# A change to a kernel

A Trainium2 kernel in raw Bass. Each change is traced through the code before it is run; then its result is given, and at the end why.

## The inputs

From the reference program:

~~~python
D_MODEL = 1024
BATCH = 1
SEQ = 256
DEPTH = 2
GRID_W = 64
CTX_LEN = 256
HEAD_DIM = 64
MIX_W = D_MODEL
Q_BLOCK = 128
ROPE_THETA = 10000.0
DIFF_HEADS = MIX_W // 2 // (2 * HEAD_DIM)
DIFF_QK = DIFF_HEADS * 2 * HEAD_DIM
DIFF_V = DIFF_HEADS * 2 * HEAD_DIM
GQA_HEADS = MIX_W // 2 // HEAD_DIM
GQA_KV_HEADS = max(1, GQA_HEADS // 4)
GQA_GROUP = GQA_HEADS // GQA_KV_HEADS
GQA_Q = GQA_HEADS * HEAD_DIM
GQA_KV_W = GQA_KV_HEADS * HEAD_DIM
AB_Q = DIFF_QK + GQA_Q
AB_KV = DIFF_QK + DIFF_V + 2 * GQA_KV_W
AB_OUT = DIFF_V + GQA_Q
WINDOW = 128
WIN_HEADS = MIX_W // 2 // HEAD_DIM
WIN_KV_HEADS = max(1, WIN_HEADS // 4)
WIN_GROUP = WIN_HEADS // WIN_KV_HEADS
WIN_Q = WIN_HEADS * HEAD_DIM
WIN_KV_W = WIN_KV_HEADS * HEAD_DIM
NA_HEADS = MIX_W // 2 // HEAD_DIM
NA_W = NA_HEADS * HEAD_DIM
NA_ROWS_MAX = 8
NA_COLS = 16
CD_Q = WIN_Q + NA_W
CD_KV = 2 * WIN_KV_W + 2 * NA_W
CD_OUT = WIN_Q + NA_W
N_GROUPS = 4
EXPERTS_PER_GROUP = 8
TOP_K_IN_GROUP = 2
MOE_BLOCK = 128
def setup_inputs(seed=0):
    out = dict(first_inputs(seed))
    for name, value in second_inputs(seed + 1).items():
        if name != "x":
            out[name + "_2"] = value
    return out
def setup_inputs(seed=0):
    import zlib
    import numpy as np
    out = dict(_drawn_inputs(seed))
    spreads = {}
    factors = {'mod_b': 5.454,
     'diff_lambda': 7.594,
     'diff_subln_g': 52.28,
     'gqa_qk_g': 63.425,
     'cd_w_out': 4.265,
     'win_sink': 40.815,
     'na_rpb': 51.881,
     'moe_b_group': 64.0,
     'moe_b_router': 54.472,
     'attn_sinks_2': 8.0}
    for name, (base, spread) in spreads.items():
        noise = np.random.default_rng([zlib.crc32(name.encode()), seed]).standard_normal(out[name].shape)
        drawn = base * np.exp(spread * noise) if base else spread * noise
        out[name] = jnp.asarray(drawn.astype(out[name].dtype))
    for name, factor in factors.items():
        out[name] = (out[name] * factor).astype(out[name].dtype)
    return out
~~~

## The kernel

This version passes the check below. Parts that the changes do not touch are left out, as marked.

~~~python
from contextlib import ExitStack
import numpy as np
import concourse.bass as bass
from concourse import mybir
ALU = mybir.AluOpType
ACT = mybir.ActivationFunctionType
AX = mybir.AxisListType
F32 = mybir.dt.float32
I32 = mybir.dt.int32
U32 = mybir.dt.uint32
P = 128
D = 1024
KC = D // P
TS = 256
HD = 64
DEPTH = 2
NE = 32
CAP = 64
FH = 512
RING = 6
NBLK = 48
FFN = 2816
FC = FFN // P
ALPHA = (2.0 * DEPTH) ** 0.25
SCALE = HD ** -0.5
NEG = -1e30
LAM_INIT = 0.2
CONSTS = {}
def build_consts():
    parts, at = [], 0
    def add(name, a):
        nonlocal at
        a = np.asarray(a, np.float32).reshape(P, -1)
        CONSTS[name] = (at, a.shape[1])
        parts.append(a)
        at += a.shape[1]
    p = np.arange(P)
    add("ident", np.eye(P))
    add("ones", np.ones((P, P)))
    add("mean_d", np.full((P, P), 1.0 / D))
    add("minus_mean_d", np.full((P, P), -1.0 / D))
    add("mean_p", np.full((P, P), 1.0 / P))
    add("mean_h", (p[:, None] // HD == p[None, :] // HD) / HD)
    add("before", p[:, None] < p[None, :])
    other = np.where(p % HD < HD // 2, p + HD // 2, p - HD // 2)
    add("swap", p[:, None] == other[None, :])
    t = np.arange(TS)
    inv = 10000.0 ** (-np.arange(HD // 4, dtype=np.float32) / np.float32(HD // 4))
    inv = inv.astype(np.float32)
    ang = np.concatenate([(t // 64).astype(np.float32)[:, None] * inv, (t % 64).astype(np.float32)[:, None] * inv], -1)
    cos, sin = np.cos(ang).T, np.sin(ang).T
    add("cos", np.tile(cos, (4, 1)))
    add("sin", np.concatenate([-sin, sin, -sin, sin], 0))
    q = (np.arange(2)[None, :] * P + p[:, None])[:, :, None]
    k = np.arange(TS)[None, None, :]
    col0 = np.clip(q % 64 - 8, 0, 48)
    add("iota", np.tile(np.arange(CAP), (P, 1)))
    add("pick_side", (p[:, None] % 32 == np.arange(2)[None, :]))
    add("place", np.tile(np.arange(34), (P, 1)))
    add("place_after", np.tile(np.arange(-1, 34), (P, 1)))
    add("falling", np.tile([4, 3, 2, 1], (P, 1)))
    add("filled", np.tile(np.arange(8) * CAP, (P, 1)))
    add("expert", p[:, None])
    add("both_halves", (p[:, None] % 64 == np.arange(36)[None, :]))
    add("eps_ln", np.full((P, 1), 1e-5))
    add("eps_rms", np.full((P, 1), 1e-6))
    add("near", np.where(np.abs(q - k) <= 128, 0.0, NEG))
    add("nbhd", np.where((k % 64 >= col0) & (k % 64 < col0 + 16), 0.0, NEG))
    add("swa", np.where((q - k >= 0) & (q - k < 128), k - q, NEG))
    add("causal", np.where(q - k >= 0, k - q, NEG))
    return np.ascontiguousarray(np.concatenate(parts, 1))
CONST_ARRAY = build_consts()
def program(nc, A, out):
    stack = ExitStack()
    with stack:
        def sb(name, shape, dt=F32):
            return stack.enter_context(nc.sbuf_tensor(name, shape, dt))
        sems = {}
        def sem(name):
            if name not in sems:
                sems[name] = stack.enter_context(nc.semaphore(name))
            return sems[name]
        def dram(name, shape, dt=F32):
            return nc.dram_tensor(name, shape, dt, kind="Internal").ap()
        NT = NE + 2
        ring = sb("ring", [P, RING, 4096])
        h = sb("h", [P, 2, KC, TS])
        a = sb("a", [P, 2, KC, TS])
        W = sb("W", [P, 15872])
        cst = sb("cst", [P, CONST_ARRAY.shape[1]])
        mods = sb("mods", [P, DEPTH, 6 * KC, 2])
        modb = sb("modb", [P, DEPTH, 6 * KC])
        lng = sb("lng", [P, 4, KC])
        lnb = sb("lnb", [P, 4, KC])
        lng2 = sb("lng2", [P, 4, KC])
        lnb2 = sb("lnb2", [P, 4, KC])
# ... lines 97 to 111 left out
        PS = stack.enter_context(nc.psum_tensor("PS", [P, 8, 512], F32))
        Xd = dram("slot_in_dram", [(NBLK + 13) * CAP, D])
        Yd = dram("slot_out_dram", [(NBLK + 10) * CAP, D])
        Bd = dram("rpb_dram", [7, 8, 64, 64])
        def C(name):
            o, n = CONSTS[name]
            return cst[:, o:o + n]
        def CR(name, n):
            return C(name).rearrange("p (t k) -> p t k", t=n)
        ident = C("ident")
        def carve(at, *shape):
            n = int(np.prod(shape))
            v = W[:, at:at + n]
            names = "abcd"[:len(shape)]
            if len(shape) > 1:
                v = v.rearrange(f"p ({' '.join(names)}) -> p {' '.join(names)}",
                                **{names[i]: shape[i] for i in range(len(shape) - 1)})
            return v
        tiles = []
        def cols(name, w, n0, n=512):
            tiles.append((name, lambda r, n=n: r[:, 0:KC * n].rearrange("p (c n) -> p c n", c=KC),
                          w[:, n0:n0 + n].rearrange("(c p) n -> p c n", p=P)))
        def rows(name, w, k0, k=512):
            c = k // P
            tiles.append((name, lambda r, c=c: r[:, 0:c * D].rearrange("p (c n) -> p c n", c=c),
                          w[k0:k0 + k, :].rearrange("(c p) n -> p c n", p=P)))
        EARLY = 6
# ... lines 139 to 176 left out
        SEG = [0, seg_start[0], seg_start[1], len(tiles)]
        def slot_of(seq):
            g = 0 if seq < SEG[1] else 1 if seq < SEG[2] else 2
            k = seq - SEG[g]
            return g, seq % RING, seq // RING + 1, k
        def loaded(slot):
            return sem(f"tile_loaded_{slot}")
        def moe_loaded(l, s, which):
            return sem(f"expert_{which}_loaded_{l}_{s}")
        def expert_bufs(l, s):
            r0 = SEG[l + 1] % RING
            if s < 2:
                three = [ring[:, (r0 + 3 * s + k) % RING, :] for k in range(3)]
            else:
                three = [a[:, :, :, :].rearrange("p s c t -> p (s c t)"), W[:, 7680:11776], W[:, 0:4096]]
            return [t.rearrange("p (c n) -> p c n", c=4 if k == 2 else KC) for k, t in enumerate(three)]
        def place(base, p):
            return slice(base + p, base + p + 1) if isinstance(p, int) else bass.ds(p + base, 1)
        used = {}
        def engine_loop(eng, start, end):
            return nc.Fori(start, end, engines=[eng.engine], hint_back_edge=True)
        class Chain:
            def __init__(self, eng, name):
                self.eng, self.sem, self.n = eng, sem(name), 0
            def __call__(self, ins):
                self.n += 1
                ins.then_inc(self.sem, 1)
                self.eng.wait_ge(self.sem, self.n)
            def mark(self, ins):
                self.n += 1
                ins.then_inc(self.sem, 1)
                return self.n
            def wait(self, n):
                self.eng.wait_ge(self.sem, n)
        stage_count = {}
        def end_stage(eng, name):
            stage_count[name] = stage_count.get(name, 0) + 1
            eng.drain().then_inc(sem("stage_ended"), 1)
            eng.wait_ge(sem("stage_ended"), 4 * stage_count[name])
# ... lines 216 to 218 left out
        def row_bank(l, j):
            return PS[:, 7 if l else 3 if j >= 4 else 2 + j % 2, 0:P]
        def mods_bank(l, j):
            return PS[:, 6 if j >= EARLY else 7, 0:P] if l else PS[:, 3, 0:P] if j >= 4 else PS[:, 4 + j % 2, 0:P]
# ... lines 223 to 227 left out
        V = carve(9216, 4, 512)
        VS = carve(11264, 4, P)
        TMP = 11776
# ... lines 231 to 236 left out
        def proj_list(l):
            L = []
            def feat(tile, m, dst, n, rms=None, rope=False):
                L.append(dict(tile=tile, kind="f", m=m, dst=dst, n=n, rms=rms, rope=rope))
            def toks(tile, c0, n, dst, nt=4):
                for t in range(nt):
                    L.append(dict(tile=tile, kind="t", c0=c0, n=n, tt=t, dst=dst[:, t, 0:n], rms=None, rope=False))
# ... lines 244 to 264 left out
        PROJ = [proj_list(0), proj_list(1)]
        BANKS = dict(proj0=3, proj1=4)
# ... lines 267 to 284 left out
        def front_list():
            L = []
            def feat(tile, dst, count=4):
                for m in range(count):
                    L.append(dict(tile=tile, kind="f", c0=m * P, dst=dst[:, m, :]))
            def toks(tile, c0, n, dst):
                for t in range(2):
                    L.append(dict(tile=tile, kind="t", c0=c0, n=n, tt=t, dst=dst[:, t, :]))
# ... lines 293 to 304 left out
        FRONT = front_list()
        LEAD = 7
        SLOTS = len(FRONT) - LEAD
        S_PS, T_PS, V_PS, D_PS = (0, 1), (2, 3), (4, 5), (6, 7)
        Sm2 = carve(11776, 2, 2, TS)
        PT2 = carve(12800, 2, 512)
        def pairs_of(l):
            U = []
# ... lines 313 to 330 left out
        PAIRS = [pairs_of(l) for l in range(DEPTH)]
        NP_ = len(PAIRS[0])
# ... lines 333 to 336 left out
        ATT = TMP
        Pm = carve(ATT, 2, 2, 512)
        PT = carve(ATT + 2048, 2, 2, 512)
# ... lines 340 to 343 left out
        def halves(k):
            return slice(HD * k, HD * k + HD)
        def pair_units(stage):
            U = []
            def add(q, k, n, v, out, diff=False, mask=None, sinks=None, raw=None):
                U.append(dict(q=[q[halves(i)] for i in range(2)], k=[k[halves(i)] for i in range(2)], n=n, v=v, out=out,
                              diff=diff, mask=mask, sinks=sinks, raw=raw))
# ... lines 351 to 375 left out
        UNITS = {s: pair_units(s) for s in ("att0", "att1")}
        NDIFF = 16
        mod_rows_at = {i: j for j, i in enumerate((1, 4, 7, 10, 13, 16))}
        subln_at = {23 + m: m for m in range(4)}
        def quad(base, v):
            return small[:, base + 2 * (v % 4):base + 2 * (v % 4) + 2]
        def hv(T, c, buf=None):
            b = h if buf is None else buf
            return b[:, :, c, :] if T == 512 else b[:, 0, c, :]
        X = dict(xrow=carve(0, 4, D), xr=carve(4096, 512), xT=carve(4608, KC, CAP), hid=carve(5632, 512),
                 sil=carve(6144, 512), hidT=carve(6656, 4, CAP), ysb=carve(6912, 512), LT=carve(6912, 512),
                 y1=carve(0, 4, D), y2=carve(7680, 4, D))
        wgr = carve(12800, KC, CAP)
        rb = 13312
        R = {}
# ... lines 391 to 397 left out
        NI, BI, EI = 0, 34, 69
        def proj_total(L):
            nr, np_ = sum(e["rms"] is not None for e in L), sum(e["rope"] for e in L)
            return dict(mm=len(L), evacuated=len(L), squared=nr, stat=nr, root=nr, normed=nr, rotated=np_, roped=np_)
        def att_total(s):
            u = len(UNITS[s])
            return dict(scores=u, max=u, exp=u, probs=u, transposed=u, turned=u, pv=u, out=u)
        TAIL = dict(mm=0, gated=0, z=KC, squared=KC, summed=0, squares=0, stats=2, roots=3, var=1,
                    near=4, centred=4, scaled=KC, normed=KC)
        LN = dict(mm=KC, gated=0, z=KC, squared=KC, summed=KC - 1, squares=KC - 2, stats=2, roots=2, var=1,
                  near=2, centred=KC - 2, scaled=KC, normed=KC)
        FAMILIES = {
# ... lines 410 to 421 left out
        def sig(tag, what):
            return sem(f"{family[tag]}_{what}")
        def at(tag, what, v):
            base = 0
            for t, totals in FAMILIES[family[tag]]:
                if t == tag:
                    return sig(tag, what), base + v
                base += totals[what]
        LN_ORDER = {s: (6, 7, 0, 1, 2, 3, 4, 5) if s[0] == "d" else tuple(range(KC)) for s in
                    ("mix0", "mix1", "mix2_0", "mix2_1", "down_0", "down_1")}
        LN_T = {s: 512 if s == "mix0" else TS for s in LN_ORDER}
        def ln_bufs(tag):
            T, b = LN_T[tag], 6656 if tag in ("mix0", "mix1") else 11776
            return {k: carve(b + i * T, T) for i, k in enumerate(("sum6", "sum7", "sq6", "msq", "std"))}
        def ln_square(tag, p):
            return carve(14848 + (p % 2) * 512, LN_T[tag])
        def tail_bufs(s):
            return {k: carve(4096 + 768 * s + 256 * i, TS) for i, k in enumerate(("msq", "std", "minus_mean"))}
        def tail_square(c):
            return carve(14848 + 256 * c if c < 4 else 11776 + 256 * (c - 4), TS)
        def tail_bank(s, c):
            return PS[:, 4 * s + c // 2, c % 2 * TS:c % 2 * TS + TS]
# ... lines 444 to 450 left out
        def wide(ap, T):
            return ap.rearrange("p (s t) -> p s t", s=2) if T == 512 else ap
        @block.tensor
        def _(pe):
            taken, held = [0], []
            def take(name):
                seq = taken[0]
                assert tiles[seq][0] == name, (tiles[seq][0], name)
                held.append(seq)
                g, slot, n, _ = slot_of(seq)
                pe.wait_ge(loaded(slot), 16 * n)
                taken[0] += 1
                return tiles[seq][1](ring[:, slot, :])
            def release(s, v, newest=False):
                used[held.pop(-1 if newest else 0)] = (s, v)
# ... lines 466 to 481 left out
            def modulation_turn(l, j):
                pe.wait_ge(sem("mod_row_copied"), 12 * l + j + 1)
                if l == 0 and 2 <= j < 4:
                    pe.wait_ge(sem("mod_taken"), j - 1)
                if l and j >= EARLY:
                    pe.wait_ge(sem("mod_taken"), 12 * l + j)
                pe.transpose(mods_bank(l, j), (late_row if l and j >= EARLY else mrow)[:, j % 2, :], ident)\
                  .then_inc(sem("mods_mm"), 1)
# ... lines 490 to 495 left out
            def project(tag, L, tile_name, x, wide):
# ... lines 497 to 499 left out
                def stats(g):
                    nonlocal n_rms
                    if g >= 0 and L[g]["rms"] is not None:
                        pe.wait_ge(*at(tag, "squared", n_rms + 1))
                        if n_rms >= 2:
                            pe.wait_ge(*at(tag, "root", n_rms - 1))
                        pe.matmul(PS[:, 4 + n_rms % 2, 0:512], C("mean_h"), sq_b[:, n_rms % 2, :],
                                  start=True, stop=True).then_inc(sig(tag, "stat"), 1)
                        n_rms += 1
                def rotate(g):
                    nonlocal n_rope
                    if g >= 0 and L[g]["rope"]:
                        pe.wait_ge(*at(tag, "evacuated", g + 1))
                        if L[g]["rms"] is not None:
                            pe.wait_ge(*at(tag, "normed", sum(x["rms"] is not None for x in L[:g + 1])))
                        if n_rope >= 2:
                            pe.wait_ge(*at(tag, "roped", n_rope - 1))
                        pe.matmul(PS[:, 6 + n_rope % 2, 0:TS], C("swap"), L[g]["dst"][:, 0:TS],
                                  start=True, stop=True).then_inc(sig(tag, "rotated"), 1)
                        n_rope += 1
                for g, e in enumerate(L):
# ... lines 521 to 524 left out
                    for c in range(KC):
# ... lines 526 to 529 left out
                        if e["kind"] == "f":
                            T = e["n"]
# ... lines 532 to 578 left out
            def attention(stage):
                U = UNITS[stage]
# ... lines 581 to 633 left out
            def out_proj(tag, tile_name, T, x):
                for g in range(KC):
                    if g % 4 == 0:
                        w = take(tile_name)
                    if g >= 6:
                        pe.wait_ge(*at(tag, "z", g - 5))
                    for c in range(KC):
                        mm = pe.matmul(PS[:, g % 6, 0:T], w[:, c, (g % 4) * P:(g % 4) * P + P], x[:, c, 0:T],
                                       start=(c == 0), stop=(c == KC - 1))
                    mm.then_inc(sig(tag, "mm"), 1)
                    if g % 4 == 3:
                        release(*at(tag, "mm", g + 1))
# ... lines 646 to 723 left out
            def tail_turn(l, tt):
                pe.wait_ge(sem("mixed"), 4 * l + tt + 1)
                for c in range(KC):
                    mm = pe.transpose(tail_bank(tt // 2, c)[:, tt % 2 * P:tt % 2 * P + P], X["y1"][:, tt, c * P:c * P + P], ident)
                    if c % 2:
                        mm.then_inc(sem("moe_back"), 1)
# ... lines 730 to 743 left out
            def tail_centre(tag, s):
                pe.wait_ge(*at(tag, "roots", 2))
                for c in range(4, KC):
                    pe.matmul(tail_bank(s, c), ident, h[:, s, c, :], start=True, stop=False)
                    pe.matmul(tail_bank(s, c), ident, tail_bufs(s)["minus_mean"], start=False, stop=True)\
                      .then_inc(sig(tag, "centred"), 1)
            def moe(l):
                T = 512 if l == 0 else TS
# ... lines 752 to 763 left out
                def turn_rows(k):
                    hf, tt = divmod(k, nt)
                    if k >= 3:
                        pe.wait_ge(sem("rows_copied"), r1 + k - 2)
                    for c in range(4):
                        mm = pe.transpose(PS[:, 4 + k % 3, c * P:c * P + P],
                                          a[:, tt // 2, 4 * hf + c, (tt % 2) * P:(tt % 2) * P + P], ident)
                    mm.then_inc(sem("rows_turned"), 1)
# ... lines 772 to 812 left out
                def turn_block():
                    for c in range(4):
                        mm = pe.transpose(PS[:, 0, c * P:c * P + P], X["xr"][:, c * P:c * P + P], ident)
                    mm.then_inc(sem(f"x_turned{l}"), 1)
# ... lines 817 to 820 left out
                def one_expert(s, at, use):
                    w1, w3, w2 = expert_bufs(l, s)
                    n = pe.value_load(tab_i[0:1, place(NI, at)], min_val=1, max_val=8)
                    b0 = pe.value_load(tab_i[0:1, place(BI + 1, at)], min_val=0, max_val=NBLK + 1)
                    ins_at, outs_at = (32 * use, 16 * use) if isinstance(use, int) else (pe.snap(use * 32), pe.snap(use * 16))
                    pe.wait_ge(moe_loaded(l, s, "in"), ins_at)
                    pe.sem_inc(sem("engine_step"), 1)
                    with engine_loop(pe, 0, n) as k:
# ... lines 829 to 833 left out
                        for hf in range(2):
                            n0 = 256 * hf
                            for c in range(KC):
                                x = X["xT"][:, 2 * (c % 4) + c // 4, :]
                                pe.matmul(PS[0:CAP, 2 + hf, 0:256], x, w1[:, c, n0:n0 + 256], start=(c == 0),
                                          stop=(c == KC - 1), skip_group_check=True)
                                mm = pe.matmul(PS[CAP:P, 2 + hf, 0:256], x, w3[:, c, n0:n0 + 256], start=(c == 0),
                                               stop=(c == KC - 1), skip_group_check=True)
                            mm.then_inc(sem(f"w13_half{l}" if hf == 0 else f"w13_done{l}"), 1)
                        def turn_hidden(hf):
                            pe.wait_ge(sem(f"hidden{l}"), halves_done[hf])
                            pe.sem_inc(sem("engine_step"), 1)
                            for c in (2 * hf, 2 * hf + 1):
                                t = pe.transpose(PS[:, 4 + hf, c * CAP:c * CAP + CAP], X["hid"][0:CAP, c * P:c * P + P],
                                                 ident[0:CAP, 0:CAP])
                            t.then_inc(sem(f"hidden_turned{l}"), 1)
                        turn_hidden(0)
# ... lines 851 to 858 left out
                        for hf in range(2):
                            pe.wait_ge(sem(f"hidden_ready{l}"), halves_done[hf])
                            pe.sem_inc(sem("engine_step"), 1)
                            for c in (2 * hf, 2 * hf + 1):
                                for h2 in range(2):
                                    mm = pe.matmul(PS[h2 * CAP:h2 * CAP + CAP, 6, :], X["hidT"][:, c, :],
                                                   w2[:, c, h2 * 512:h2 * 512 + 512], start=(c == 0), stop=(c == 3),
                                                   skip_group_check=True)
# ... lines 867 to 962 left out
        def _(act):
# ... lines 964 to 990 left out
                def bias_in(t, r):
                    for kr in range(4):
                        act.dma_start(rpbT[64 * r:64 * r + 64, t, :, 64 * kr:64 * kr + 64],
                                      Bd[kr - (2 * t + r) + 3].rearrange("h q k -> q h k")).then_inc(sem("rpb_loaded"), 16)
# ... lines 995 to 1001 left out
                def root(g):
                    nonlocal n_rms
                    if g >= 0 and L[g]["rms"] is not None:
                        act.wait_ge(*at(tag, "stat", n_rms + 1))
                        if n_rms >= 2:
                            act.wait_ge(*at(tag, "normed", n_rms - 1))
                        act.activation(rs_b[:, n_rms % 2, :], PS[:, 4 + n_rms % 2, :], ACT.Sqrt, bias=C("eps_rms"))\
                           .then_inc(sig(tag, "root"), 1)
                        n_rms += 1
# ... lines 1011 to 1039 left out
            def attention(stage):
                U = UNITS[stage]
# ... lines 1042 to 1082 left out
                def evacuate(g):
                    e = FRONT[g]
                    act.wait_ge(*at(tag, "mm", g + 1))
                    n = TS if e["kind"] == "f" else e["n"]
                    act.activation(e["dst"], PS[:, D_PS[g % 2], 0:n], ACT.Copy).then_inc(sig(tag, "evacuated"), 1)
# ... lines 1088 to 1132 left out
                        act.wait_ge(*at(tag, "z", g - 1))
                    for s in range(T // TS):
                        ins = act.activation(carve(13824 + (g % 2) * 512 + s * TS, TS), PS[:, g % 6, s * TS:s * TS + TS],
                                             ACT.Copy, scale=mods[:, l, 2 * KC + g, s:s + 1])
                    ins.then_inc(sig(tag, "gated"), 1)
                    if g:
                        ln_squared(tag, g - 1)
            def ln_squared(tag, p):
                T = LN_T[tag]
                act.wait_ge(*at(tag, "z", p + 1))
                if p >= 2:
                    act.wait_ge(*at(tag, "squares", max(1, p - 2)))
                act.activation(wide(ln_square(tag, p), T), hv(T, LN_ORDER[tag][p]), ACT.Square)\
                   .then_inc(sig(tag, "squared"), 1)
            def layernorm(tag, gain, bias):
                T, B = LN_T[tag], ln_bufs(tag)
                if tag not in ("mix0", "mix1"):
                    act.activation(small[:, 49:50], C("eps_ln"), ACT.Sqrt)
                for p in range(KC - 1 if tag in ("mix0", "mix1") else 0, KC):
                    ln_squared(tag, p)
                act.wait_ge(*at(tag, "stats", 1))
                act.activation(B["msq"], PS[:, 6, 0:T], ACT.Square).then_inc(sig(tag, "roots"), 1)
                act.wait_ge(*at(tag, "var", 1))
                act.activation(B["std"], B["msq"], ACT.Sqrt, bias=C("eps_ln")).then_inc(sig(tag, "roots"), 1)
                for c in range(KC):
                    act.wait_ge(*at(tag, "scaled", c + 1))
                    act.activation(hv(T, c), hv(T, c), ACT.Identity, scale=gain[:, c:c + 1], bias=bias[:, c:c + 1])\
                       .then_inc(sig(tag, "normed"), 1)
            def tail_weight(l, tt):
                act.wait_ge(sem(f"y_gathered_{tt}"), 32 * (l + 1))
                act.activation(X["y1"][:, tt, :], X["y1"][:, tt, :], ACT.Copy, scale=w12[:, 0, tt:tt + 1])\
                   .then_inc(sem("weighted"), 1)
            def tail_squares(tag, s, chunks):
                for c in chunks:
                    act.wait_ge(*at(tag, "z", c + 1))
                    act.activation(tail_square(c), h[:, s, c, :], ACT.Square).then_inc(sig(tag, "squared"), 1)
            def tail_norm(tag, l, s):
                B = tail_bufs(s)
                act.wait_ge(*at(tag, "stats", 1))
                act.activation(B["msq"], tail_bank(s, 0), ACT.Square).then_inc(sig(tag, "roots"), 1)
                act.activation(B["minus_mean"], tail_bank(s, 0), ACT.Copy, scale=-1.0).then_inc(sig(tag, "roots"), 1)
                act.wait_ge(*at(tag, "var", 1))
                act.activation(B["std"], B["msq"], ACT.Sqrt, bias=C("eps_ln")).then_inc(sig(tag, "roots"), 1)
                for c in range(KC):
                    act.wait_ge(*at(tag, "scaled", c + 1))
                    act.activation(h[:, s, c, :], h[:, s, c, :], ACT.Identity, scale=lng[:, 2 * l + 1, c:c + 1],
                                   bias=lnb[:, 2 * l + 1, c:c + 1]).then_inc(sig(tag, "normed"), 1)
            def moe(l):
                T = 512 if l == 0 else TS
                nt = T // P
                if l == 0:
                    act.wait_ge(sem("blocks_zeroed"), 16 * 13)
                act.wait_ge(sem("logit_rows"), 2 * l + 1)
                act.activation(X["LT"][:, 0:T], PS[:, 2, 0:T], ACT.Copy).then_inc(sem("logit_rows_copied"), 1)
                r1 = 0 if l == 0 else 8
                for k in range(2 * nt):
                    hf, tt = divmod(k, nt)
                    act.wait_ge(sem("rows_turned"), r1 + k + 1)
                    act.activation(X["xrow"][:, tt, hf * 512:hf * 512 + 512], PS[:, 4 + k % 3, :], ACT.Copy)\
                       .then_inc(sem("rows_copied"), 1)
                act.wait_ge(sem("group_max"), l + 1)
                act.activation(R["ge"][:, 0:nt, :], R["ge"][:, 0:nt, :], ACT.Exp).then_inc(sem("group_exp"), 1)
                act.wait_ge(sem("pair_diff"), l + 1)
                act.activation(R["f"][:, 2, 0:nt], R["f"][:, 2, 0:nt], ACT.Exp).then_inc(sem("pair_exp"), 1)
                act.wait_ge(sem("routed"), l + 1)
                def rows_in(row):
                    for q in range(2):
                        act.dma_start(X["xr"][q * CAP:q * CAP + CAP, :], Xd[row, q * 512:q * 512 + 512])\
                           .then_inc(sem(f"xr_landed{l}"), 16)
                def block_in():
                    act.activation(X["xT"], PS[:, 0, :].rearrange("p (c t) -> p c t", c=KC), ACT.Copy)\
                       .then_inc(sem(f"x_ready{l}"), 1)
                act.wait_ge(sem("x_scattered"), 128 if l == 0 else 192)
                rows_in(slice(0, CAP))
                act.wait_ge(sem("outs_zeroed"), 16 * (NBLK * CAP // 256))
                act.wait_ge(sem(f"x_turned{l}"), 1)
                block_in()
                rows_in(slice(CAP, 2 * CAP))
                triples = act.value_load(np_i[0:1, 0:1], min_val=2, max_val=11)
                def one_expert(s, at, use):
                    act.activation(small[:, 48:49], C("eps_ln"), ACT.Silu)
                    n = act.value_load(tab_i[0:1, place(NI, at)], min_val=1, max_val=8)
                    b0 = act.value_load(tab_i[0:1, place(BI + 1, at)], min_val=0, max_val=NBLK + 1)
                    with engine_loop(act, 0, n) as k:
                        j1 = act.snap(b0 + k + 1)
                        j2 = act.snap(b0 + k + 2)
                        stored = act.snap((b0 + k + 1) * 32)
                        for hf in range(2):
                            n0 = 256 * hf
                            act.wait_ge(sem(f"w13_done{l}" if hf else f"w13_half{l}"), j2 if hf else j1)
                            act.sem_inc(sem("engine_step"), 1)
                            act.activation(X["sil"][CAP:P, n0:n0 + 256], PS[0:CAP, 2 + hf, 0:256], ACT.Silu)\
                               .then_inc(sem(f"silu{l}"), 1)
                        act.wait_ge(sem(f"x_turned{l}"), j2)
                        act.sem_inc(sem("engine_step"), 1)
                        block_in()
                        rows_in(bass.ds(b0 * CAP + k * CAP + 2 * CAP, CAP))
                        act.wait_ge(sem(f"y_stored{l}"), stored)
                        act.sem_inc(sem("engine_step"), 1)
                        act.wait_ge(sem(f"w2_done{l}"), j2)
                        act.sem_inc(sem("engine_step"), 1)
                        act.activation(X["ysb"], PS[:, 6, :], ACT.Copy).then_inc(sem(f"y_copied{l}"), 1)
                        act.wait_ge(sem(f"y_copied{l}"), j2)
                        act.sem_inc(sem("engine_step"), 1)
                        for h2 in range(2):
                            act.dma_start(Yd[bass.ds(b0 * CAP + k * CAP, CAP), h2 * 512:h2 * 512 + 512],
                                          X["ysb"][h2 * CAP:h2 * CAP + CAP, :]).then_inc(sem(f"y_stored{l}"), 16)
                if l:
                    for s in range(2):
                        one_expert(s, s, 1)
                with engine_loop(act, 0, triples) as i:
                    for q in range(3):
                        if l:
                            one_expert((q + 2) % 3, i * 3 + (q + 2), i + (2 if q else 1))
                        else:
                            one_expert(q, i * 3 + q, i + 1)
                final = act.value_load(tab_i[0:1, bass.ds(triples * 3 + BI + 2 * l, 1)], min_val=0, max_val=NBLK + 1)
                extent = act.value_load(tab_i[0:1, bass.ds(triples * 3 - 1 + 2 * l, 1)], min_val=1, max_val=8)
                act.wait_ge(sem(f"y_stored{l}"), act.snap((final + extent + 1) * 32))
                act.sem_inc(sem("engine_step"), 1)
                act.sem_inc(sem("y_all"), 1)
                act.wait_ge(sem(f"xr_landed{l}"), act.snap((final + extent + 2) * 32))
                act.sem_inc(sem("engine_step"), 1)
                end_stage(act, "act")
                act.activation(small[:, 49:50], C("eps_ln"), ACT.Sqrt)
                tail_weight(l, 0)
                tail_weight(l, 1)
                tail_squares(f"moe{l}_0", 0, range(0, 4))
                if l == 0:
                    tail_weight(l, 2)
                tail_squares(f"moe{l}_0", 0, range(4, KC))
                if l == 0:
                    tail_weight(l, 3)
                tail_norm(f"moe{l}_0", l, 0)
            project("proj0", PROJ[0], (kraw, kT[:, 4:6, :], 512))
            attention("att0")
            gated("mix0", 0, 512)
            layernorm("mix0", lng[:, 0, :], lnb[:, 0, :])
            moe(0)
            project("proj1", PROJ[1], (kraw, kT[:, 4:6, :], 512), rpb=True)
            attention("att1")
            gated("mix1", 1, TS)
            layernorm("mix1", lng[:, 2, :], lnb[:, 2, :])
            moe(1)
            for l in range(DEPTH):
                front(l)
                tag = f"branch_{l}"
                act.wait_ge(*at(f"front_{l}", "evacuated", len(FRONT)))
                for b in range(3):
# ... lines 1282 to 1295 left out
        def _(dve):
# ... lines 1297 to 1300 left out
            def take_mod_tile(l, j):
                dve.wait_ge(sem("mods_mm"), 12 * l + j + 1)
                part = mods_bank(l, j).rearrange("p (j r) -> p j r", r=32)[:, :, 0:2]
                bias = modb[:, l, 4 * j:4 * j + 4].unsqueeze(2).to_broadcast([P, 4, 2])
                o = mods[:, l, 4 * j:4 * j + 4, :]
                if j // 2 in (1, 4):
                    ins = dve.scalar_tensor_tensor(out=o, in0=part, scalar=1.0, in1=bias, op0=ALU.add, op1=ALU.add)
                else:
                    ins = dve.tensor_tensor(o, part, bias, ALU.add)
                ins.then_inc(sem("mod_taken"), 1)
            def copy_mod_row(l, j):
                dve.wait_ge(sem("mod_rows"), 12 * l + j + 1)
                if j >= 2:
                    dve.wait_ge(sem("mods_mm"), 12 * l + j - 1)
                dve.tensor_copy((late_row if l and j >= EARLY else mrow)[:, j % 2, :], row_bank(l, j)).then_inc(sem("mod_row_copied"), 1)
# ... lines 1316 to 1321 left out
            def modulate(l, shift, T, tag=None):
                for c in range(KC):
                    if tag:
                        dve.wait_ge(*at(tag, "normed", c + 1))
                    for s in range(T // TS):
                        ins = dve.tensor_scalar(a[:, s, c, :], h[:, s, c, :], mods[:, l, (shift + 1) * KC + c, s:s + 1],
                                                mods[:, l, shift * KC + c, s:s + 1], ALU.mult, ALU.add)
                    if shift == 3:
                        ins.then_inc(sem("a_ready"), 1)
                    else:
                        ins.then_inc(sem("first_a_ready"), 1)
# ... lines 1333 to 1404 left out
            def attention(stage):
                U = UNITS[stage]
# ... lines 1407 to 1463 left out
                def finish(v):
                    u, b = U[v], 2 * (v % 2)
                    dve.wait_ge(*at(tag, "exp", v + 1))
                    total, inverse = small[:, 16 + b:18 + b], small[:, 32 + b:34 + b]
                    if u["sink"]:
                        link(dve.tensor_tensor(total, total, small[:, 24 + b:26 + b], ALU.add))
                    link(dve.reciprocal(inverse, total))
                    for i in range(2):
                        p = Sm2[:, v % 2, i, 0:u["n"]]
                        ins = dve.tensor_scalar(p, p, inverse[:, i:i + 1], None, ALU.mult)
                    ins.then_inc(sig(tag, "probs"), 1)
# ... lines 1475 to 1510 left out
            def residual(tag, T, gated):
                if gated:
                    dve.memset(wgr[:, :, 36:CAP], 0.0).then_inc(sem("router_cleared"), 1)
                B = ln_bufs(tag)
                for p, g in enumerate(LN_ORDER[tag]):
# ... lines 1516 to 1537 left out
            def layernorm(tag):
                T, B = LN_T[tag], ln_bufs(tag)
                def near(c):
                    dve.tensor_tensor(hv(T, c), hv(T, c), wide(PS[:, 6, 0:T], T), ALU.subtract).then_inc(sig(tag, "near"), 1)
# ... lines 1542 to 1556 left out
            def tail_mix(l, tt):
                dve.wait_ge(sem("weighted"), 4 * l + tt + 1)
                dve.scalar_tensor_tensor(out=X["y1"][:, tt, :], in0=X["y2"][:, tt, :], scalar=w12[:, 1, tt:tt + 1],
                                         in1=X["y1"][:, tt, :], op0=ALU.mult, op1=ALU.add).then_inc(sem("mixed"), 1)
            def tail_residual(tag, l, s):
                for c in range(KC):
                    dve.wait_ge(sem("moe_back"), 16 * l + 4 * (2 * s + 1) + c // 2 + 1)
                    dve.scalar_tensor_tensor(out=h[:, s, c, :], in0=tail_bank(s, c), scalar=mods[:, l, 5 * KC + c, s:s + 1],
                                             in1=h[:, s, c, :], op0=ALU.mult, op1=ALU.add).then_inc(sig(tag, "z"), 1)
            def tail_norm(tag, l, s):
                B = tail_bufs(s)
                def near(c):
                    dve.tensor_tensor(h[:, s, c, :], h[:, s, c, :], B["minus_mean"], ALU.add).then_inc(sig(tag, "near"), 1)
                def next_input(c):
                    dve.wait_ge(*at(tag, "normed", c + 1))
                    dve.tensor_scalar(a[:, s, c, :], h[:, s, c, :], mods[:, 1, KC + c, s:s + 1], mods[:, 1, c, s:s + 1],
                                      ALU.mult, ALU.add).then_inc(sem("next_a_ready"), 1)
# ... lines 1574 to 1596 left out
            def moe(l):
                T = 512 if l == 0 else TS
# ... lines 1599 to 1605 left out
                G = L[:, :, 0:4]
# ... lines 1607 to 1651 left out
                dve.tensor_scalar(key, ident[0:NE, 0:NE], rank, None, ALU.mult).then_inc(sem("block_counts"), 1)
                link(dve.tensor_scalar(R["nbB"][0:NE, :], C("ones")[0:NE, :], hn[:, 8:9], float(CAP), ALU.mult, ALU.mult))
                link(dve.tensor_tensor(R["eh"][0:NE, :], C("expert")[0:NE, :], hn[:, 0:1], ALU.mult))
                dve.wait_ge(sem("orders"), 4 * l + 1)
# ... lines 1656 to 1675 left out
                SL = PS[:, 1, 0:NE * nt].rearrange("p (t e) -> p t e", e=NE)
# ... lines 1677 to 1715 left out
                def one_expert(s, at, use):
                    n = dve.value_load(tab_i[0:1, place(NI, at)], min_val=1, max_val=8)
                    b0 = dve.value_load(tab_i[0:1, place(BI + 1, at)], min_val=0, max_val=NBLK + 1)
                    with engine_loop(dve, 0, n) as k:
                        halves_done = [dve.snap((b0 + k) * 2 + 1), dve.snap((b0 + k) * 2 + 2)]
                        for hf in range(2):
                            n0 = 256 * hf
                            dve.wait_ge(sem(f"silu{l}"), halves_done[hf])
                            dve.sem_inc(sem("engine_step"), 1)
                            dve.tensor_tensor(X["hid"][0:CAP, n0:n0 + 256], X["sil"][CAP:P, n0:n0 + 256],
                                              PS[CAP:P, 2 + hf, 0:256], ALU.mult).then_inc(sem(f"hidden{l}"), 1)
                            dve.wait_ge(sem(f"hidden_turned{l}"), halves_done[hf])
                            dve.sem_inc(sem("engine_step"), 1)
                            dve.tensor_copy(X["hidT"][:, 2 * hf:2 * hf + 2, :],
                                            PS[:, 4 + hf, 2 * hf * CAP:2 * hf * CAP + 2 * CAP].rearrange("p (c t) -> p c t", c=2))\
                               .then_inc(sem(f"hidden_ready{l}"), 1)
                if l:
# ... lines 1733 to 1756 left out
            modulate(0, 3, 512, "mix0")
            moe(0)
            project("proj1", PROJ[1])
            dve.wait_ge(sem("consts_loaded"), 32)
            dve.wait_ge(sem("rpb_loaded"), 16 * 16)
            for hn in range(8):
                dve.scalar_tensor_tensor(out=rpbT[:, :, hn, :], in0=rpbT[:, :, hn, :], scalar=1.0 / SCALE,
                                         in1=CR("nbhd", 2), op0=ALU.mult, op1=ALU.add)
            end_stage(dve, "dve")
            attention("att1")
            residual("mix1", TS, True)
            layernorm("mix1")
            modulate(1, 3, TS, "mix1")
            moe(1)
            for l in range(DEPTH):
                front(l)
                tag = f"branch_{l}"
                for b in range(3):
                    dve.wait_ge(*at(tag, "gates", b + 1))
                    for m in range(KC):
                        dve.wait_ge(*at(tag, "mm", b * KC + m + 1))
                        if b == 0:
                            dve.tensor_tensor(M2[:, m, :], G2[b][:, m, :], PS[:, m, 0:TS], ALU.mult)\
                               .then_inc(sig(tag, "merged"), 1)
                        else:
                            link(dve.tensor_tensor(mt2[:, m % 2, :], G2[b][:, m, :], PS[:, m, 0:TS], ALU.mult))
                            dve.tensor_tensor(M2[:, m, :], M2[:, m, :], mt2[:, m % 2, :], ALU.add)\
                               .then_inc(sig(tag, "merged"), 1)
                residual(f"mix2_{l}", TS, False)
                layernorm(f"mix2_{l}")
                tag = f"ffn_{l}"
                for k in range(FC):
                    j, m = divmod(k, 4)
                    nm = min(4, FC - 4 * j)
                    dve.wait_ge(*at(tag, "silu", k + 1))
                    dve.wait_ge(*at(tag, "mm", 8 * j + nm + m + 1))
                    dve.tensor_tensor(hid2[:, k, :], sg2[:, m, :], PS[:, 4 + m, 0:TS], ALU.mult).then_inc(sig(tag, "hid"), 1)
                residual(f"down_{l}", TS, False)
                layernorm(f"down_{l}")
        @block.gpsimd
        def _(pool):
            link = Chain(pool, "pool_link")
            def idle(n):
                for _ in range(n):
                    end_stage(pool, "pool")
            def moe(l):
                T = 512 if l == 0 else TS
                nt = T // P
                pool.sem_inc(sem(f"y_stored{l}"), 32)
                pool.sem_inc(sem(f"y_copied{l}"), 1)
                pool.sem_inc(sem(f"w13_done{l}"), 1)
                pool.sem_inc(sem(f"w2_done{l}"), 1)
                pool.wait_ge(sem("dest"), l + 1)
                pool.wait_ge(sem("rows_copied"), 8 if l == 0 else 12)
                for tt in range(nt):
                    for k in range(2):
                        pool.indirect_dma_start(out=Xd[0:NBLK * CAP, :],
                                                out_offset=bass.IndirectOffsetOnAxis(ap=dest_i[:, k, tt:tt + 1], axis=0),
                                                in_=X["xrow"][:, tt, :], in_offset=None).then_inc(sem("x_scattered"), 16)
                end_stage(pool, "pool")
                pool.wait_ge(sem("y_all"), l + 1)
                for tt in range(nt):
                    for k, y in enumerate((X["y1"], X["y2"])):
                        pool.indirect_dma_start(out=y[:, tt, :], out_offset=None, in_=Yd[0:NBLK * CAP, :],
                                                in_offset=bass.IndirectOffsetOnAxis(ap=dest_i[:, k, tt:tt + 1], axis=0))\
                            .then_inc(sem(f"y_gathered_{tt}"), 16)
            idle(1)
            zeros = carve(5760, TS)
            pool.memset(zeros, 0.0).then_inc(sem("zero_rows"), 1)
            pool.wait_ge(sem("zero_rows"), 1)
            wide_zeros = zeros.unsqueeze(1).to_broadcast([P, 8, TS])
            for b in range(13):
                pool.dma_start(Xd[b * 256:b * 256 + 256, :].rearrange("(p r) (k n) -> p (r k) n", p=P, n=TS), wide_zeros)\
                    .then_inc(sem("blocks_zeroed"), 16)
            for b in range(NBLK * CAP // 256):
                pool.dma_start(Yd[b * 256:b * 256 + 256, :].rearrange("(p r) (k n) -> p (r k) n", p=P, n=TS), wide_zeros)\
                    .then_inc(sem("outs_zeroed"), 16)
            idle(1)
            pool.wait_ge(sem("blocks_zeroed"), 16 * 13)
            moe(0)
            for c in range(KC):
                pool.wait_ge(*at("moe0_0", "normed", c + 1))
                pool.tensor_scalar(guess_in[:, c, :], h[:, 0, c, :], mods[:, 1, 4 * KC + c, 0:1], mods[:, 1, 3 * KC + c, 0:1],
                                   ALU.mult, ALU.add).then_inc(sem("guess_in"), 1)
            idle(2)
            moe(1)
        @block.sync
        def _(sp):
            def load(seq):
                g, slot, n, k = slot_of(seq)
                name, view, src = tiles[seq]
                sp.dma_start(view(ring[:, slot, :]), src).then_inc(loaded(slot), 16)
            def expert(l, s, e):
                for k, w in enumerate(("moe_w1", "moe_w3", "moe_w2")):
                    c = 4 if k == 2 else KC
                    if isinstance(e, int):
                        src = A[w][l, e].rearrange("(c p) n -> p c n", c=c)
                    else:
                        src = A[w][l, bass.ds(e, 1)].rearrange("a (c p) n -> p (a c) n", c=c)
                    yield k, expert_bufs(l, s)[k], src, moe_loaded(l, s, "out" if k == 2 else "in")
            sp.wait_ge(sem("c_loaded"), 16)
            for g in range(3):
                for seq in range(SEG[g], SEG[g + 1]):
                    k = seq - SEG[g]
                    if g == 0 and k >= RING:
                        sp.wait_ge(*used[seq - RING])
                    elif g > 0 and k < RING:
                        l = g - 1
                        if k % 3 == 0:
                            last = sp.value_load(tab_i[0:1, bass.ds(triples * 3 + BI - 1 + 3 * l + k // 3, 1)],
                                                 min_val=0, max_val=NBLK + 1)
                            done = sp.snap(last + 1)
                        what = "w2_done" if k % 3 == 2 else "w13_done"
                        sp.wait_ge(sem(f"{what}{l}"), done)
                        if k == 1:
                            sp.wait_ge(sem(f"y_gathered_{1 if l else 3}"), 32 * (l + 1))
                    elif g > 0:
                        sp.wait_ge(*used[seq - RING])
                    load(seq)
                if g < 2:
                    l = g
                    sp.wait_ge(*((sem("guessed"), 1) if l else (sem("routed"), 1)))
                    for s in range(2):
                        first = guess_i[0:1, s:s + 1] if l else tab_i[0:1, EI + s:EI + s + 1]
                        e = sp.value_load(first, min_val=0, max_val=NE - 1)
                        for k, dst, src, landed in expert(l, s, e):
                            sp.wait_ge(*used[SEG[g + 1] - RING + 3 * s + k])
                            if l == 0 and s == 0 and k == 2:
                                sp.wait_ge(sem("xr_landed0"), 32)
                            sp.dma_start(dst, src).then_inc(landed, 16)
                    sp.wait_ge(sem("routed"), l + 1)
                    triples = sp.value_load(np_i[0:1, 0:1], min_val=2, max_val=11)
                    e = sp.value_load(tab_i[0:1, EI + 2:EI + 3], min_val=0, max_val=NE - 1)
                    sp.wait_ge(sem(f"xr_landed{l}"), 32)
                    for k, dst, src, landed in expert(l, 2, e):
                        sp.dma_start(dst, src).then_inc(landed, 16)
                    def next_expert(s, at):
                        e = sp.value_load(tab_i[0:1, place(EI, at)], min_val=0, max_val=NE - 1)
                        ahead = sp.value_load(tab_i[0:1, place(BI - 1, at)], min_val=0, max_val=NBLK + 1)
                        done = sp.snap(ahead + 1)
                        for k, dst, src, landed in expert(l, s, e):
                            what = "w2_done" if k == 2 else "w13_done"
                            sp.wait_ge(sem(f"{what}{l}"), done)
                            sp.dma_start(dst, src).then_inc(landed, 16)
                    if l:
                        next_expert(0, 3)
                        next_expert(1, 4)
                    with engine_loop(sp, 1, triples) as i:
                        for q in range(3):
                            next_expert((q + 2 * l) % 3, i * 3 + (q + 2 * l))
def kernel(**inputs):
    import concourse.bacc as _bacc
    from concourse.bass_utils import run_bass_kernel_spmd as _run
    def get(n):
        return np.asarray(inputs[n])
    def chunks(v):
        v = v.reshape(v.shape[:-1] + (-1, P))
        return np.moveaxis(v, -1, 0)
# ... lines 1915 to 1938 left out
    for name, v in arrays.items():
        v = np.ascontiguousarray(v)
        maps[f"in_{name}"] = v
        aps[name] = nc.dram_tensor(f"in_{name}", v.shape, mybir.dt.from_np(v.dtype), kind="ExternalInput").ap()
    out = nc.dram_tensor("out_dram", (P, KC, TS), F32, kind="ExternalOutput").ap()
# ... lines 1944 to 1947 left out
~~~

## The check

Each version is built for the chip and then run in the instruction-level simulator with its race detector on. The run must end, and the outputs must be finite and agree with the reference within bounds. A version can fail by a data race, a semaphore race, a deadlock, NaN or inf, wrong values, a read of memory that it has not written, or a refusal by the build. The simulator fills memory that was never written with NaN and refuses most reads of bytes that still belong to an earlier tile. The race detector takes semaphore waits and drains, with what follows from them, as order. Queue order serves between TensorE's matmuls and transposes, except in the row-tile case below; on another engine it does not order a compute instruction's write after an earlier compute instruction's read, whatever the distance. It also counts as data races, when nothing orders them, two engines on one PSUM bank and 32-partition quadrant, reads included; two matmuls from different row tiles of one tiling mode into one bank and quadrant; and two Pool instructions in which different Q7 cores both read or both write the same 16 partitions, the cores being counted from each operand's start partition. A wait on an engine's compute instruction covers its earlier compute instructions. Most reads of SBUF or PSUM bytes last written under another tensor's name are refused, padding included.

## Change 1, to the kernel above

~~~diff
--- before.py
+++ after.py
@@ -1828,9 +1828,6 @@
             for b in range(13):
                 pool.dma_start(Xd[b * 256:b * 256 + 256, :].rearrange("(p r) (k n) -> p (r k) n", p=P, n=TS), wide_zeros)\
                     .then_inc(sem("blocks_zeroed"), 16)
-            for b in range(NBLK * CAP // 256):
-                pool.dma_start(Yd[b * 256:b * 256 + 256, :].rearrange("(p r) (k n) -> p (r k) n", p=P, n=TS), wide_zeros)\
-                    .then_inc(sem("outs_zeroed"), 16)
             idle(1)
             pool.wait_ge(sem("blocks_zeroed"), 16 * 13)
             moe(0)
~~~

### Trace

1. The diff has one hunk, in the `block.gpsimd` body. It removes the loop `for b in range(NBLK * CAP // 256)` with its `pool.dma_start(Yd[...], wide_zeros)` and `.then_inc(sem("outs_zeroed"), 16)`. Touched: DRAM tensor `Yd` ("slot_out_dram"), the read of `zeros` (W columns 5760 to 6015), and semaphore `outs_zeroed`. The `Xd` loop with `blocks_zeroed`, the `idle(1)` calls and the wait on `blocks_zeroed` stay.

2. Size of the removed work. NBLK = 48 and CAP = 64, so NBLK * CAP = 3072 and 3072 // 256 = 12 DMAs. Trip b = 0 covered rows 0 to 255, b = 6 rows 1536 to 1791, and b = 11 rows 2816 to 3071. Each added 16 on completion, so the semaphore ended at 12 * 16 = 192.

3. Waits that go with the removed block. In the scalar engine's `moe(l)` there is `act.wait_ge(sem("outs_zeroed"), 16 * (NBLK * CAP // 256))`, which is a wait for 192. It stands outside any `if l`, so it is issued for l = 0 and again for l = 1. The diff does not touch it.

4. Does another printed line raise `outs_zeroed`? The Pool prologue of `moe` does `pool.sem_inc` on `y_stored{l}`, `y_copied{l}`, `w13_done{l}` and `w2_done{l}`, none of them this semaphore. The remaining memset loop raises only `blocks_zeroed`. The sync body raises `loaded(slot)` and the expert semaphores. The printed ACT, DVE and PE lines do not name it. `sem(name)` makes one semaphore per name, and nothing printed gives it an initial value. The wait therefore faces 0 >= 192. Some ACT, DVE and PE lines are left out and are not guessed at. The removed loop is the only printed producer, and its total matches the waited value exactly.

5. Is the wait reached in l = 0? Before it stand `blocks_zeroed` >= 208, fed by 13 remaining DMAs of 16 each, then `logit_rows`, `rows_turned`, `group_max`, `pair_diff`, `routed` and `x_scattered` >= 128. For l = 0, nt = 4, so Pool issues 4 * 2 = 8 scatters of 16, which is 128. Pool gets to them through `dest` and `rows_copied` >= 8, and ACT's copy loop of 2 * nt = 8 trips supplies the latter. None of these depends on `outs_zeroed`, so ACT arrives, issues `rows_in(slice(0, CAP))` and stops at the wait.

6. What follows from ACT stopping? `block_in()` is never issued, so `x_ready0` gets no increment from it, and the `one_expert` loops on ACT never start. `y_all` is raised by `act.sem_inc(sem("y_all"), 1)` after those loops, while Pool ends its own stage and stands at `pool.wait_ge(sem("y_all"), l + 1)`. The sync engine needs `sem("xr_landed0")` >= 32 for its third expert tile; the first `rows_in` supplies that through two DMAs of 16, so sync goes on, but later it needs `w13_done0` and `w2_done0` counts that the expert blocks produce. DVE's `one_expert` waits on `silu0`, which only ACT's loop is printed to raise. No engine's progress can release ACT.

7. Would the missing zeroes alone have mattered? `pool.indirect_dma_start(out=y[:, tt, :], ..., in_=Yd[0:NBLK * CAP, :], ...)` gathers only the rows named by `dest_i`, and the operand spans the whole range, including blocks that no expert stores. That could be a read of unwritten DRAM. It lies behind `y_all`, though, which never rises, so it is not met.

8. Is there an earlier new race? The removal only takes away readers of `zeros` and writers of `Yd`. The `Xd` DMAs still read `zeros` after `pool.wait_ge(sem("zero_rows"), 1)`, and ACT's wait on `blocks_zeroed` still precedes its writes into `xrow` at W columns 0 to 4095 and into `LT` at 6912. No new overlap appears, and no operand or allocation changes, so an instruction refusal has no ground here.

9. Weighing: the wait for 192 on a semaphore left at 0 is certain on every schedule, and it comes ahead of the possible unwritten gather. The forecast is that ACT waits for ever in `moe(0)` at `outs_zeroed`, with the other engines piling up behind it, and the version fails by a hang.

Verdict before the run: it deadlocks (chance of passing: 2 in 100).

### Result

The version deadlocked.

~~~text
DeadlockException: Deadlock detected!
simulate(): machine quiescent with 5 timeline(s) still parked — deadlock:
  The program has branches, so an instruction said to be still to come may never run.
  Core 0: ACT is stuck at I-7453 (EventSemaphore, just before kernel.py:1203): outs_zeroed (Sem231) is 0 and must be >= 192. Nothing found on this core adds to it.
  Core 0: PE is stuck at I-2000 (EventSemaphore, just before kernel.py:838): x_ready0 (Sem161) is 0 and must be >= 1. ACT I-7454 (Activation, kernel.py:1203) would add 1, but comes 1 instruction after I-7453, where ACT is stuck; 3 more instructions would add to it.
  Core 0: SP is stuck at I-13740 (FusedRegOps, just before kernel.py:1897): w13_done0 (Sem163) is 1 and must be >= 5. PE I-2032 (Matmult, kernel.py:840) would add 1, but comes 32 instructions after I-2000, where PE is stuck; 2 more instructions would add to it.
  Core 0: DVE is stuck at I-10350 (EventSemaphore, just before kernel.py:1725): silu0 (Sem232) is 0 and must be >= 1. ACT I-7515 (Activation, kernel.py:1224) would add 1, but comes 26 instructions after I-7453, where ACT is stuck; 5 more instructions would add to it.
  Core 0: PL is stuck at I-12682 (EventSemaphore, just before kernel.py:1820): stage_ended (Sem122) is 9 and must be >= 12. ACT I-7794 (Drain, just before kernel.py:1257) would add 1, but comes 132 instructions after I-7453, where ACT is stuck; 14 more instructions would add to it.
~~~

## Trying a fix

Steps 3 to 6 found this fault. ACT's I-7453 is the wait for `outs_zeroed` >= 192, whose twelve producing DMAs were removed; the 0 and "Nothing found on this core adds to it" confirm it. The PE, SP, DVE and PL lines follow from it. The orphaned wait must go too.

~~~diff
--- before.py
+++ after.py
@@ -1205,5 +1205,4 @@
                 act.wait_ge(sem("x_scattered"), 128 if l == 0 else 192)
                 rows_in(slice(0, CAP))
-                act.wait_ge(sem("outs_zeroed"), 16 * (NBLK * CAP // 256))
                 act.wait_ge(sem(f"x_turned{l}"), 1)
                 block_in()
~~~

With the wait gone, ACT goes on to `x_turned0` and `block_in()`, for both layers. Reads of `zeros` by the `Xd` DMAs stay ordered by `blocks_zeroed` before `hid` is written. The risk is step 7: the gathers name all of `Yd[0:NBLK * CAP, :]`, of which some rows are now never written. The rows in `dest_i` should be stored before `y_all`, but a check of the whole operand would refuse it. Chance of passing: 64 in 100.

The patched version passed the check.

The run confirms that the orphaned wait was the only thing holding the version: without it all five engines finish, and the outputs agree. The patch cures the fault and gives up nothing of the change. The whole-operand refusal that the forecast feared did not come. That no gather needs an unwritten `Yd` row is shown for these inputs only: the lines that fill `dest_i` are left out, so the printed code does not settle it for others. The patched version was not run on a chip. A bare `sem_inc` on Pool would also satisfy the wait, but there is no zeroing left for it to order.

## Why change 1 failed

The deciding rule comes from the code and the message: a `wait_ge` needs increments that reach its value. In the passing kernel the removed loop supplied them, and the wait put the zeroing of `Yd` before the expert stores. With the zeroing gone there is nothing left to order.

A chip would hang too: the hang page of the Trainium skill names unsatisfiable semaphore waits as a cause.

The trace in hindsight. The forecast was right. Steps 3 to 5 decided it: the surviving wait for 192, no other printed producer, and ACT reaching it. Step 4 left a doubt over unseen lines, which "Nothing found on this core adds to it" settles.

Step 4 is false where it says that the printed ACT, DVE and PE lines "do not name it": ACT's wait names `outs_zeroed`. None of those lines raises it, so the step's conclusion holds.

Step 6 is false on Pool: "Pool ends its own stage and stands at" the `y_all` wait. The true place is earlier, inside `end_stage(pool, "pool")`, with `stage_ended` at 9 against 12; ACT's drain is among the missing increments.

Step 7's possible gather of never-written `Yd` rows was hidden by the hang. The patched version zeroes no row of `Yd`, reaches the gathers and passes, so that possibility did not become a failure with the checked inputs.

To carry over. When instructions that increment a semaphore are removed, find every wait on that semaphore and recompute its constant from the increments that remain; where none remain, give the wait another producer, or remove it after checking that nothing else relied on its order or on the data.
